# A change to a kernel

A Trainium2 kernel in raw Bass. Each change is traced through the code before it is run; then its result is given, and at the end why.

## The inputs

From the reference program:

~~~python
D_MODEL = 1024
BATCH = 1
SEQ = 2048
DEPTH = 2
M_HEADS = 4
M_DHV = D_MODEL // M_HEADS
M_DHQK = M_DHV // 2
M_QK = M_HEADS * M_DHQK
M_V = M_HEADS * M_DHV
M_PROJ = 2 * M_QK + 2 * M_V + 2 * M_HEADS
CHUNK = 64
CONV_W = 3
N_MLSTM_LAYERS = (DEPTH + 1) // 2
N_CONV_LAYERS = DEPTH // 2
N_EXPERTS = 16
N_GROUPS = 4
EXPERTS_PER_GROUP = N_EXPERTS // N_GROUPS
TOP_K = 2
D_EXPERT = D_MODEL // 2
EPS = 1e-6
kernel_name = "hybrid_mlstm_shortconv_grouped_moe_adaln"
_drawn_inputs = setup_inputs
def setup_inputs(seed: int = 0) -> dict:
    key = jax.random.key(seed)
    ks = jax.random.split(key, 24)
    D = D_MODEL
    f32 = jnp.float32
    nrm = lambda k, shape, s: jax.random.normal(k, shape, f32) * s
    b_gates = jnp.concatenate([
        nrm(ks[7], (N_MLSTM_LAYERS, M_HEADS), 0.1),
        3.0 + nrm(ks[8], (N_MLSTM_LAYERS, M_HEADS), 0.5)], axis=-1)
    return {
        "x": nrm(ks[0], (BATCH, SEQ, D), 1.0),
        "c": nrm(ks[1], (BATCH, D), 1.0),
        "norm1_g": 1.0 + nrm(ks[2], (DEPTH, D), 0.02),
        "norm2_g": 1.0 + nrm(ks[3], (DEPTH, D), 0.02),
        "w_ada": nrm(ks[4], (DEPTH, D, 6 * D), 0.5 * D ** -0.5),
        "b_ada": nrm(ks[5], (DEPTH, 6 * D), 0.02),
        "m_w_in": nrm(ks[6], (N_MLSTM_LAYERS, D, M_PROJ), D ** -0.5),
        "m_b_gates": b_gates,
        "m_norm_g": 1.0 + nrm(ks[9], (N_MLSTM_LAYERS, M_V), 0.02),
        "m_w_out": nrm(ks[10], (N_MLSTM_LAYERS, M_V, D), M_V ** -0.5),
        "c_w_in": nrm(ks[11], (N_CONV_LAYERS, D, 3 * D), D ** -0.5),
        "c_conv_w": nrm(ks[12], (N_CONV_LAYERS, CONV_W, D), CONV_W ** -0.5),
        "c_conv_b": nrm(ks[13], (N_CONV_LAYERS, D), 0.02),
        "c_w_out": nrm(ks[14], (N_CONV_LAYERS, D, D), D ** -0.5),
        "w_router": nrm(ks[15], (D, N_EXPERTS), D ** -0.5),
        "b_router": nrm(ks[16], (N_EXPERTS,), 0.01),
        "e_w_gate": nrm(ks[17], (DEPTH, N_EXPERTS, D, D_EXPERT), D ** -0.5),
        "e_w_up": nrm(ks[18], (DEPTH, N_EXPERTS, D, D_EXPERT), D ** -0.5),
        "e_w_down": nrm(ks[19], (DEPTH, N_EXPERTS, D_EXPERT, D), D_EXPERT ** -0.5),
        "final_g": 1.0 + nrm(ks[20], (D,), 0.02),
    }
def setup_inputs(seed=0):
    import zlib
    import numpy as np
    out = dict(_drawn_inputs(seed))
    spreads = {}
    factors = {'m_norm_g': 3.358, 'c_conv_b': 4.148, 'final_g': 2.956}
    for name, (base, spread) in spreads.items():
        noise = np.random.default_rng([zlib.crc32(name.encode()), seed]).standard_normal(out[name].shape)
        drawn = base * np.exp(spread * noise) if base else spread * noise
        out[name] = __import__('jax').numpy.asarray(drawn.astype(out[name].dtype))
    for name, factor in factors.items():
        out[name] = (out[name] * factor).astype(out[name].dtype)
    return out
~~~

## The kernel

This version passes the check below. Parts that the changes do not touch are left out, as marked.

~~~python
import concourse.bass as bass
from concourse import mybir
from contextlib import ExitStack
F32 = mybir.dt.float32
F32R = mybir.dt.float32r
I32 = mybir.dt.int32
ACT = mybir.ActivationFunctionType
ALU = mybir.AluOpType
AX = mybir.AxisListType
P = 128
D = 1024
T = 2048
KT = D // P
NT = T // P
HALF = 512
NBLK = T // HALF
HEADS = 4
# ... lines 18 to 24 left out
DE = 512
FT = DE // P
# ... lines 27 to 33 left out
class Phase:
# ... lines 35 to 45 left out
    def ps(self, name, shape):
        return self.stack.enter_context(self.nc.psum_tensor(f"{self.name}_{name}", shape, F32))
# ... lines 48 to 52 left out
def split_mm(pe, out, lhs, rhs, start, stop):
    pe.matmul(out, lhs[0], rhs[0], start=start, stop=False)
    pe.matmul(out, lhs[0], rhs[1], start=False, stop=False)
    return pe.matmul(out, lhs[1], rhs[0], start=False, stop=stop)
# ... lines 57 to 80 left out
def adaln(nc, c, w_ada, b_ada, mod_rows, cond, ones, ident):
    with Phase(nc, "ada") as ph:
        ccol = ph.sb("ccol", [P, KT])
        sig = ph.sb("sig", [P, KT])
# ... lines 85 to 87 left out
        psum = ph.ps("psum", [P, ADA_FIRST, D])
# ... lines 89 to 91 left out
        sig_ready = ph.sem("sig_ready")
# ... lines 93 to 99 left out
        with ph.block() as block:
# ... lines 101 to 113 left out
            def _(pool):
                pool.memset(ones[:, :], 1.0).then_inc(ones_ready, 1)
                pool.memset(ident[:, :], 0.0).then_inc(id0, 1)
                pool.wait_ge(id0, 1)
                pool.affine_select(out=ident[:, :], in_=ident[:, :], compare_op=ALU.not_equal, fill=1.0,
# ... lines 119 to 121 left out
            def _(act):
                act.wait_ge(c_in, 16)
                act.activation(sig[:, :], ccol[:, :], ACT.Sigmoid).then_inc(sig_ready, 1)
            @block.vector
            def _(dve):
                dve.wait_ge(sig_ready, 1)
                dve.tensor_tensor(cond[:, :], ccol[:, :], sig[:, :], ALU.mult).then_inc(cond_ready, 1)
# ... lines 129 to 143 left out
            def _(pe):
                pe.wait_ge(ones_ready, 1)
                for g in range(ADA_FIRST):
                    pe.wait_ge(mac, (g + 1) * KT)
                    for h in range(2):
                        last = pe.matmul(psum[0:1, g, h * HALF:(h + 1) * HALF], ones[:, 0:1],
                                         acc[:, g, h * HALF:(h + 1) * HALF], start=True, stop=True)
                    last.then_inc(sum_ready, 1)
def in_proj(nc, layer, x_src, x_dst, norm_g, mod_rows, w_in, out_t, ident, combine=None, gates=None, conv=None, blank=None, ada=None):
    with Phase(nc, f"in{layer}") as ph:
        u_hi = ph.sb("u_hi", [P, KT, T], F32R)
        u_lo = ph.sb("u_lo", [P, KT, T], F32R)
        w_raw = ph.sb("w_raw", [P, RING, KT, P])
        w_hi = ph.sb("w_hi", [P, RING, KT, P], F32R)
        w_lo = ph.sb("w_lo", [P, RING, KT, P], F32R)
        work = ph.sb("work", [P, (11 if combine else 9) * D])
        junk = ph.sb("junk", [P, D])
        view = lambda at, n: work[:, at * D:(at + n) * D]
# ... lines 162 to 176 left out
        psum_t = ph.ps("psum_t", [P, RING, D])
        psum_o = ph.ps("psum_o", [P, NBLK, HALF])
# ... lines 179 to 251 left out
        UM, HI, LO = (-1, -2, -3) if combine else (0, -1, -1)
        with ph.block() as block:
# ... lines 254 to 323 left out
            def _(pool):
                pool.memset(mhalf[:, :], -0.5).then_inc(const_ready, 1)
                pool.wait_ge(const_ready, 1)
                def gather(n, s, count):
# ... lines 328 to 330 left out
                    for j, dst in enumerate((row_a, row_b)):
                        pool.indirect_dma_start(dst[:, s, :], None, ys, bass.IndirectOffsetOnAxis(ap=idx[:, s, j:j + 1], axis=0)).then_inc(rows_in[s], 16)
# ... lines 333 to 373 left out
            def _(act):
# ... lines 375 to 381 left out
                def split_w(blocks, loaded, s):
# ... lines 383 to 385 left out
                    act.activation(w_hi[:, s, :, :], w_raw[:, s, :, :], ACT.Copy).then_inc(w_hi_ready, 1)
                def weigh(i, s, n):
                    act.wait_ge(rows_in[slot(s, n)], 32 * uses(i, s, n))
                    act.wait_ge(wts_ready, upto(i, s, n))
                    act.activation(row_a[:, slot(s, n), :], row_a[:, slot(s, n), :], ACT.Copy, scale=wts[:, slot(s, n), 0:1]).then_inc(ra_ready, 1)
                def step(i, s):
# ... lines 392 to 398 left out
                    if live(i, s, HI):
                        act.wait_ge(tr_done, upto(i, s, HI))
                        act.activation(u_hi[:, :, bass.ds((i * RING + (s + HI)) * P, P)],
                                       psum_t[:, slot(s, HI), :].rearrange("p (k t) -> p k t", k=KT), ACT.Copy).then_inc(hi_done, 1)
# ... lines 403 to 408 left out
                if gates:
                    act.wait_ge(gw_in, 32)
                    act.activation(gw_hi[:, :, :], gw_raw[:, :, :], ACT.Copy).then_inc(gw_ready, 1)
# ... lines 412 to 415 left out
                def body(i, q, more):
                    if conv:
                        if q % 3 == 0:
                            j = q // 3
                            for b in range(NBLK):
                                act.wait_ge(y_ready, i * (2 * NBLK) + NBLK * j + b + 1)
                                act.wait_ge(blk_done, i * (CH * NBLK) + NBLK * q + b + 1)
                                act.activation(c_rows[:, b * HALF:(b + 1) * HALF], psum_o[:, b, :], ACT.Copy).then_inc(ev_act, 1)
                    else:
                        act.wait_ge(out_done[q % RING], 16 * i + 16)
                        for b in range(NBLK):
                            act.wait_ge(blk_done, i * (CH * NBLK) + NBLK * q + b + 1)
                            act.activation(stage[:, q % RING, b * HALF:(b + 1) * HALF], psum_o[:, b, :], ACT.Copy).then_inc(ev_act, 1)
# ... lines 429 to 436 left out
                if gates:
                    for b in range(NBLK):
                        act.wait_ge(blk_done, NCHUNK * NBLK + b + 1)
                        act.activation(gate_rows[0:8, b * HALF:(b + 1) * HALF], psum_o[0:8, b, :], ACT.Identity, bias=gbias[0:8, 0:1]).then_inc(gates_ev, 1)
            @block.vector
            def _(dve):
# ... lines 443 to 451 left out
                def split_w(n1, s):
                    dve.wait_ge(w_hi_ready, n1)
                    dve.tensor_tensor(w_lo[:, s, :, :], w_raw[:, s, :, :], w_hi[:, s, :, :].bitcast(F32), ALU.subtract).then_inc(w_lo_ready, 1)
                def low(i, s):
                    if live(i, s, LO):
                        dve.wait_ge(hi_done, upto(i, s, LO + RING))
                        dst = bass.ds((i * RING + (s + LO)) * P, P)
                        dve.tensor_tensor(u_lo[:, :, dst], psum_t[:, slot(s, LO), :].rearrange("p (k t) -> p k t", k=KT),
                                          u_hi[:, :, dst].bitcast(F32), ALU.subtract).then_inc(lo_done, 1)
# ... lines 461 to 492 left out
                if gates:
                    dve.wait_ge(gw_ready, 1)
                    dve.tensor_tensor(gw_lo[:, :, :], gw_raw[:, :, :], gw_hi[:, :, :].bitcast(F32), ALU.subtract).then_inc(gw_ready, 1)
# ... lines 496 to 501 left out
                def body(i, q, more):
                    if conv:
# ... lines 504 to 507 left out
                        if kind == 1:
                            for b in range(NBLK):
                                cs, at = c_rows[:, b * HALF:(b + 1) * HALF], b * HALF
                                dve.wait_ge(ev_act, n0 + (NBLK + b + 1))
                                dve.wait_ge(blk_done, i * (CH * NBLK) + NBLK * q + b + 1)
                                dve.tensor_tensor(z_rows[:, 2 + at:2 + at + HALF], cs, psum_o[:, b, :], ALU.mult).then_inc(z_ready, 1)
                            for b in range(NBLK):
                                cs, at = c_rows[:, b * HALF:(b + 1) * HALF], b * HALF
# ... lines 516 to 518 left out
                                dve.tensor_scalar(cs, z_rows[:, 2 + at:2 + at + HALF], tap[:, j, 2:3], tap[:, j, 3:4],
                                                  ALU.mult, ALU.add).then_inc(zc_ready, 1)
                                for m, o in ((1, 1), (0, 0)):
                                    dve.wait_ge(zc_ready, i * (2 * NBLK * 3) + 3 * (NBLK * j + b) + 2 - m)
                                    dve.scalar_tensor_tensor(out=cs, in0=z_rows[:, o + at:o + at + HALF], scalar=tap[:, j, m:m + 1],
                                                             in1=cs, op0=ALU.mult, op1=ALU.add).then_inc(zc_ready, 1)
                        if kind == 2:
                            dve.wait_ge(out_done[j], 16 * i + 16)
                            dve.wait_ge(zc_ready, i * (2 * NBLK * 3) + 3 * NBLK * (j + 1))
                            for b in range(NBLK):
                                dve.wait_ge(blk_done, i * (CH * NBLK) + NBLK * q + b + 1)
                                dve.tensor_tensor(stage[:, j, b * HALF:(b + 1) * HALF], c_rows[:, b * HALF:(b + 1) * HALF], psum_o[:, b, :],
# ... lines 531 to 558 left out
            def _(pe):
                with pe.Fori(0, NT // RING) as i:
                    for s in range(RING):
# ... lines 562 to 565 left out
                        for k in range(KT):
                            last = pe.transpose(psum_t[:, s, k * P:(k + 1) * P], u[:, s, k * P:(k + 1) * P], ident[:, :])
                        last.then_inc(tr_done, 1)
                pe.wait_ge(hi_done, NT + RING)
                pe.wait_ge(lo_done, NT + RING)
                def block_of(b, rows, wh, wl):
                    ts = slice(b * HALF, (b + 1) * HALF)
                    for k in range(KT):
                        last = split_mm(pe, psum_o[0:rows, b, :], (wh[:, k, :], wl[:, k, :]),
                                        (u_hi[:, k, ts], u_lo[:, k, ts]), k == 0, k == KT - 1)
                    last.then_inc(blk_done, 1)
                    return last
                def body(i, q):
                    pe.wait_ge(w_lo_ready, i * CH + (q + 1))
                    for b in range(NBLK):
# ... lines 581 to 590 left out
                        block_of(b, P, w_hi[:, q % RING], w_lo[:, q % RING])
                with pe.Fori(0, LOOPED) as i:
                    for q in range(CH):
                        body(i, q)
                    if ada:
                        pe.wait_ge(mac, i * KT + (KT + RING))
                        pe.wait_ge(row_ready, i + 1)
                        for h in range(2):
                            hs = slice(h * HALF, (h + 1) * HALF)
                            last = pe.matmul(psum_t[0:1, 0, hs], ones[:, 0:1], ada_acc[:, hs], start=True, stop=True)
                        last.then_inc(sum_ready, 1)
# ... lines 602 to 609 left out
def mlstm(nc, proj_t, gates_t, gate_d, norm_g, h_t, ident):
    HC = HEADS * NT
    V1 = DV + 1
    SCALE = float(DQK) ** -0.5
    with Phase(nc, "rec") as ph:
# ... lines 615 to 654 left out
        ps_k = ph.ps("ps_k", [P, HEADS, P])
        ps_v = ph.ps("ps_v", [P, KT, P])
        ps_s = ph.ps("ps_s", [P, HEADS, P])
        ps_n = ph.ps("ps_n", [P, RING, HALF])
        ps_c = ph.ps("ps_c", [P, RING, HALF])
# ... lines 660 to 699 left out
        sig_ready = ph.sem("sig_ready")
# ... lines 701 to 704 left out
        with ph.block() as block:
# ... lines 706 to 751 left out
            def _(pool):
# ... lines 753 to 763 left out
                def step(i, s):
# ... lines 765 to 767 left out
                    if live(i, s):
                        pool.wait_ge(sig_ready, upto(i, s))
# ... lines 770 to 776 left out
            def _(act):
# ... lines 778 to 792 left out
                def prepare(i, s, n):
                    q = slot(s, n)
                    act.wait_ge(v_tr, upto(i, s, n))
                    act.activation(val[:, q, :, 0:DV], ps_v[:, :, :].rearrange("p (h a) d -> p h (a d)", h=HEADS), ACT.Copy).then_inc(val_ready, 1)
                    act.wait_ge(masked, upto(i, s, n))
                    act.activation(arg[:, :, :], arg[:, :, :], ACT.Exp).then_inc(exp_ready, 1)
                def evacuate(i, s):
                    act.wait_ge(h_tr, upto(i, s))
                    for h in range(HEADS):
# ... lines 802 to 804 left out
                        act.activation(numer[:, s, h, :], ps_n[:, h % RING, 0:V1], ACT.Copy).then_inc(num_ev, 1)
# ... lines 806 to 818 left out
            def _(dve):
# ... lines 820 to 825 left out
                dve.scalar_tensor_tensor(out=lf[:, :], in0=gf[:, :], scalar=0.0, in1=tmp[:, :], op0=ALU.min, op1=ALU.subtract).then_inc(pre, 1)
# ... lines 827 to 829 left out
                dve.tensor_tensor(g[:, :], gi[:, :], b[:, :], ALU.subtract).then_inc(pre, 1)
# ... lines 831 to 867 left out
                def update(i, s):
                    dve.wait_ge(tanh_ready, upto(i, s))
                    dve.tensor_scalar(sgate[:, s, :, :], sgate[:, s, :, :], 0.5, 0.5, ALU.mult, ALU.add).then_inc(sig_ready, 1)
# ... lines 871 to 913 left out
            def _(pe):
# ... lines 915 to 917 left out
                for a, src in enumerate((g, wk, enm)):
                    last = pe.transpose(ps_s[:, a, 0:HC], src[:, :], ident[0:HC, 0:HC])
                last.then_inc(tok_tr, 1)
                def prepare(i, s, n, first=False):
# ... lines 922 to 926 left out
                    for h in range(HEADS):
                        last = pe.transpose(ps_k[:, h, :], pt[:, q, HEADS + h, :], ident[:, :])
                    last.then_inc(k_tr, 1)
                    for h in range(HEADS):
                        last = pe.matmul(ps_s[:, h, :], pt[:, q, HEADS + h, :], pt[:, q, h, :], start=True, stop=True)
                    last.then_inc(s_done, 1)
# ... lines 933 to 935 left out
                    for r in range(KT):
                        last = pe.transpose(ps_v[:, r, :], pt[:, q, KT + r, :], ident[:, :])
                    last.then_inc(v_tr, 1)
# ... lines 939 to 951 left out
                def transpose_out(i, s, n):
                    pe.wait_ge(hn_ready, upto(i, s, n))
                    pe.wait_ge(val_ready, upto(i, s, 1) if live(i, s, 1) else NT)
                    for r in range(KT):
                        last = pe.transpose(ps_v[:, r, :], numer[:, slot(s, n), r // 2, (r % 2) * P:(r % 2 + 1) * P], ident[:, :])
                    last.then_inc(h_tr, 1)
# ... lines 958 to 969 left out
def out_proj(nc, layer, h_t, w_out, x_src, x_dst, u_dst, norm_g, mod_rows, w_router, logits, ident):
    WS = 4
    with Phase(nc, f"out{layer}") as ph:
        w_raw = ph.sb("w_raw", [P, WS, D])
        w_hi = ph.sb("w_hi", [P, KT, D], F32R)
        w_lo = ph.sb("w_lo", [P, KT, D], F32R)
# ... lines 976 to 984 left out
        u_hi = ph.sb("u_hi", [P, KT, P], F32R)
        u_lo = ph.sb("u_lo", [P, KT, P], F32R)
# ... lines 987 to 993 left out
        psum_o = ph.ps("psum_o", [P, RING, D])
        psum_t = ph.ps("psum_t", [P, D])
        psum_r = ph.ps("psum_r", [P, RING, E])
# ... lines 997 to 1007 left out
        gated = ph.sem("gated")
# ... lines 1009 to 1025 left out
        with ph.block() as block:
            @block.sync
            def _(sp):
# ... lines 1029 to 1040 left out
                for g, dst in ((2, gate_b), (3, shift_b), (4, scale_b)):
                    sp.dma_start(dst[:, :], rowcast(mod_rows[MOD_L * layer + g:MOD_L * layer + g + 1, :])).then_inc(mod_in, 16)
# ... lines 1043 to 1085 left out
            def _(act):
# ... lines 1087 to 1090 left out
                def split_h(products, loaded, s):
# ... lines 1092 to 1094 left out
                    act.activation(h_hi[:, s, :, :], h_raw[:, s, :, :], ACT.Copy).then_inc(h_hi_ready, 1)
                split_h(None, 16, 0)
                for k in range(KT):
                    act.wait_ge(w_in[k % WS], 16 * (k // WS + 1))
                    act.activation(w_hi[:, k, :], w_raw[:, k % WS, :], ACT.Copy).then_inc(w_hi_ready, 1)
# ... lines 1100 to 1102 left out
                act.activation(wr_hi[:, :, :], wr_raw[:, :, :], ACT.Copy).then_inc(w_hi_ready, 1)
                def logits_of(i, s, n):
                    act.wait_ge(r_done, upto(i, s, n))
                    act.activation(logits[:, bass.ds(i * RING + (s + n), 1), :].rearrange("p a e -> p (a e)"),
                                   psum_r[:, s, :], ACT.Copy).then_inc(logits_ready, 1)
                def split_u(i, s, n):
                    act.wait_ge(tr_done, upto(i, s, n))
                    act.activation(u_hi[:, :, :], psum_t[:, :].rearrange("p (k t) -> p k t", k=KT), ACT.Copy).then_inc(u_hi_ready, 1)
# ... lines 1111 to 1134 left out
            def _(dve):
                def split_h(n1, s):
                    dve.wait_ge(h_hi_ready, n1)
                    dve.tensor_tensor(h_lo[:, s, :, :], h_raw[:, s, :, :], h_hi[:, s, :, :].bitcast(F32), ALU.subtract).then_inc(h_lo_ready, 1)
                split_h(1, 0)
                for k in range(KT):
                    dve.wait_ge(w_hi_ready, k + 1)
                    dve.tensor_tensor(w_lo[:, k, :], w_raw[:, k % WS, :], w_hi[:, k, :].bitcast(F32), ALU.subtract).then_inc(w_lo_ready, 1)
# ... lines 1143 to 1149 left out
                dve.tensor_tensor(wr_lo[:, :, :], wr_raw[:, :, :], wr_hi[:, :, :].bitcast(F32), ALU.subtract).then_inc(w_lo_ready, 1)
                def residual(i, s):
# ... lines 1152 to 1154 left out
                    dve.tensor_tensor(xo[:, s, :], psum_o[:, s, :], gate_b[:, :], ALU.mult).then_inc(gated, 1)
                    dve.wait_ge(gated, n)
                    dve.wait_ge(x_in[s], 16 * i + 16)
                    dve.tensor_tensor(xo[:, s, :], xo[:, s, :], xin[:, s, :], ALU.add).then_inc(xo_ready, 1)
                def split_u(i, s, n):
                    dve.wait_ge(u_hi_ready, upto(i, s, n))
                    dve.tensor_tensor(u_lo[:, :, :], psum_t[:, :].rearrange("p (k t) -> p k t", k=KT), u_hi[:, :, :].bitcast(F32), ALU.subtract).then_inc(u_lo_ready, 1)
# ... lines 1162 to 1185 left out
            def _(pe):
                def project(i, s, h, first=False):
                    if h == 0:
                        pe.wait_ge(h_lo_ready, upto(i, s))
                        if not first:
                            pe.wait_ge(gated, upto(i, s, -RING))
                    hs = slice(h * HALF, (h + 1) * HALF)
                    for k in range(KT):
                        if first and s == 0 and h == 0:
                            pe.wait_ge(w_lo_ready, k + 1)
                        last = split_mm(pe, psum_o[:, s, hs], (h_hi[:, s, k, :], h_lo[:, s, k, :]),
                                        (w_hi[:, k, hs], w_lo[:, k, hs]), k == 0, k == KT - 1)
                    if h == 1:
                        last.then_inc(mm_done, 1)
                def transpose_u(i, s, n, slot):
                    pe.wait_ge(u_ready, upto(i, s, n))
                    pe.wait_ge(u_lo_ready, upto(i, s, n - 1))
                    for k in range(KT):
                        last = pe.transpose(psum_t[:, k * P:(k + 1) * P], u[:, slot, k * P:(k + 1) * P], ident[:, :])
                    last.then_inc(tr_done, 1)
                def logit(i, s, n):
                    pe.wait_ge(u_lo_ready, upto(i, s, n))
                    pe.wait_ge(logits_ready, upto(i, s, n))
                    for k in range(KT):
                        last = split_mm(pe, psum_r[:, s, :], (u_hi[:, k, :], u_lo[:, k, :]), (wr_hi[:, k, :], wr_lo[:, k, :]), k == 0, k == KT - 1)
                    last.then_inc(r_done, 1)
# ... lines 1212 to 1217 left out
                for k in range(KT):
                    last = pe.transpose(psum_t[:, k * P:(k + 1) * P], u[:, 0, k * P:(k + 1) * P], ident[:, :])
                last.then_inc(tr_done, 1)
# ... lines 1221 to 1229 left out
def routing(nc, layer, logits, b_router, pos, pair_w, starts, tok_idx):
    with Phase(nc, f"rt{layer}") as ph:
# ... lines 1232 to 1240 left out
        before = ph.sb("before", [P, P])
# ... lines 1242 to 1265 left out
        ps_rank = ph.ps("ps_rank", [P, NT, E])
        ps_tot = ph.ps("ps_tot", [P, NT, E])
        ps_tab = ph.ps("ps_tab", [P, MAX_TILES])
# ... lines 1269 to 1277 left out
        with ph.block() as block:
# ... lines 1279 to 1296 left out
            def _(dve):
# ... lines 1298 to 1311 left out
                dve.tensor_tensor(work[:, :, :], logits[:, :, :], over_e(col[:, :]), ALU.subtract).then_inc(centred, 1)
                dve.wait_ge(exp_ready, 1)
                link(dve.tensor_reduce(col[:, :], work[:, :, :], AX.X, ALU.add))
                link(dve.reciprocal(rec[:, :], col[:, :]))
                link(dve.tensor_tensor(probs[:, :, :], work[:, :, :], over_e(rec[:, :]), ALU.mult))
                link(dve.tensor_tensor(sel[:, :, :], probs[:, :, :], brb[:, :].unsqueeze(1).to_broadcast([P, NT, E]), ALU.add))
                pair = sel[:, :, :].rearrange("p t (g a b) -> p (t g a) b", g=GROUPS, a=2)
                link(dve.tensor_tensor(sums[:, :, :].rearrange("p g a -> p (g a)"), pair[:, :, 0], pair[:, :, 1], ALU.add))
                link(dve.tensor_tensor(maxs[:, :, :].rearrange("p g a -> p (g a)"), pair[:, :, 0], pair[:, :, 1], ALU.max))
                flat = gs[:, :, :].rearrange("p t g -> p (t g)")
                link(dve.tensor_tensor(flat, maxs[:, :, 0], maxs[:, :, 1], ALU.add))
                link(dve.tensor_tensor(flat, flat, sums[:, :, 0], ALU.max))
                link(dve.tensor_tensor(flat, flat, sums[:, :, 1], ALU.max))
                def first_max(out, x, n):
                    wide = lambda c: c.unsqueeze(2).to_broadcast([P, NT, n])
                    link(dve.tensor_reduce(col[:, :], x, AX.X, ALU.max))
                    link(dve.tensor_tensor(out, x, wide(col[:, :]), ALU.is_equal))
                    link(dve.tensor_tensor(out, out, rev[:, 0:n].unsqueeze(1).to_broadcast([P, NT, n]), ALU.mult))
                    link(dve.tensor_reduce(col[:, :], out, AX.X, ALU.max))
                    link(dve.tensor_tensor(out, out, wide(col[:, :]), ALU.is_equal))
                first_max(ing[:, :, :], gs[:, :, :], GROUPS)
                link(dve.tensor_scalar(ing[:, :, :], ing[:, :, :], 1.0, BIG, ALU.subtract, ALU.mult))
                link(dve.tensor_tensor(sel[:, :, :].rearrange("p t (g a) -> p (t g) a", g=GROUPS), sel[:, :, :].rearrange("p t (g a) -> p (t g) a", g=GROUPS),
                                       ing[:, :, :].rearrange("p t g -> p (t g)").unsqueeze(2).to_broadcast([P, NT * GROUPS, PER_G]), ALU.add))
                first_max(oh[:, 0, :, :], sel[:, :, :], E)
                link(dve.scalar_tensor_tensor(out=sel[:, :, :], in0=oh[:, 0, :, :], scalar=-4.0 * BIG, in1=sel[:, :, :], op0=ALU.mult, op1=ALU.add))
                first_max(oh[:, 1, :, :], sel[:, :, :], E)
                dve.tensor_tensor(mask[:, :, :], oh[:, 0, :, :], oh[:, 1, :, :], ALU.add).then_inc(mask_ready, 1)
                for j in range(2):
                    link(dve.tensor_tensor(work[:, :, :], probs[:, :, :], oh[:, j, :, :], ALU.mult))
                    link(dve.tensor_reduce(pair_w[:, j, :], work[:, :, :], AX.X, ALU.add))
                link(dve.tensor_tensor(col[:, :], pair_w[:, 0, :], pair_w[:, 1, :], ALU.add))
                link(dve.reciprocal(rec[:, :], col[:, :]))
                for j in range(2):
                    link(dve.tensor_tensor(pair_w[:, j, :], pair_w[:, j, :], rec[:, :], ALU.mult))
                dve.wait_ge(counted, 1)
                link(dve.tensor_copy(tot[:, :, :], ps_tot[:, :, :].rearrange("p t e -> p e t")))
                et = lambda x: x[:, :, :].rearrange("p e t -> p (e t)")
                link(dve.tensor_tensor_scan(et(incl), et(reset), et(tot), 0.0, ALU.mult, ALU.add))
                link(dve.tensor_tensor(tot[:, :, :], incl[:, :, :], tot[:, :, :], ALU.subtract))
                link(dve.tensor_tensor(gt[:, :, :], incl[:, :, NT - 1:NT].to_broadcast([P, E, NT]), thr[:, :].unsqueeze(1).to_broadcast([P, E, NT]), ALU.is_gt))
                link(dve.tensor_reduce(tiles[:, :], gt[:, :, :], AX.X, ALU.add))
                link(dve.tensor_scalar(tiles[:, :], tiles[:, :], 1.0, None, ALU.max))
                link(dve.memset(ends[:, 0:1], 0.0))
                link(dve.tensor_tensor_scan(ends[:, 1:E + 1], ones[:, 0:E], tiles[:, :], 0.0, ALU.mult, ALU.add))
                link(dve.tensor_copy(starts[0:1, :], ends[0:1, :]))
                link(dve.tensor_scalar(base[:, :], ends[:, 0:E], float(P), None, ALU.mult))
                link(dve.tensor_tensor(slot[:, :, :], ps_rank[:, :, :], tot[:, :, :].rearrange("p e t -> p t e"), ALU.add))
                link(dve.tensor_tensor(slot[:, :, :], slot[:, :, :], base[:, :].unsqueeze(1).to_broadcast([P, NT, E]), ALU.add))
                for j in range(2):
                    link(dve.tensor_tensor(work[:, :, :], slot[:, :, :], oh[:, j, :, :], ALU.mult))
                    link(dve.tensor_reduce(posf[:, j, :], work[:, :, :], AX.X, ALU.add))
                link(dve.tensor_copy(ai[:, :, :], posf[:, :, :]))
                link(dve.tensor_scalar(ai[:, :, :], ai[:, :, :], 7, None, ALU.arith_shift_right))
                link(dve.tensor_copy(af[:, :, :], ai[:, :, :]))
                link(dve.scalar_tensor_tensor(out=bf[:, :, :], in0=af[:, :, :], scalar=-float(P), in1=posf[:, :, :], op0=ALU.mult, op1=ALU.add))
                link(dve.tensor_scalar(pos[:, :, :], posf[:, :, :], float(P), None, ALU.add))
                pairs = lambda x: x[:, :, :].rearrange("p j t -> p (j t)").unsqueeze(2)
                link(dve.tensor_tensor(ob[:, :, :], io128[:, :].unsqueeze(1).to_broadcast([P, 2 * NT, P]), pairs(bf).to_broadcast([P, 2 * NT, P]), ALU.is_equal))
                link(dve.tensor_tensor(oa[:, :, :], io128[:, 0:MAX_TILES].unsqueeze(1).to_broadcast([P, 2 * NT, MAX_TILES]),
                                       pairs(af).to_broadcast([P, 2 * NT, MAX_TILES]), ALU.is_equal))
                for j in range(2):
                    link(dve.tensor_tensor(oa[:, j * NT:(j + 1) * NT, :], oa[:, j * NT:(j + 1) * NT, :], tid[:, :].unsqueeze(2).to_broadcast([P, NT, MAX_TILES]), ALU.mult))
                dve.sem_inc(hot_ready, 1)
                dve.wait_ge(tab_done, 1)
                dve.tensor_copy(tok_idx[:, :], ps_tab[:, :])
            @block.tensor
            def _(pe):
                pe.wait_ge(iota_ready, 6)
                pe.wait_ge(mask_ready, 1)
                flat = mask[:, :, :].rearrange("p t e -> p (t e)")
                pe.matmul(ps_rank[:, :, :].rearrange("p t e -> p (t e)"), before[:, :], flat, start=True, stop=True)
                pe.matmul(ps_tot[:, :, :].rearrange("p t e -> p (t e)"), ones[:, :], flat, start=True, stop=True).then_inc(counted, 1)
                pe.wait_ge(hot_ready, 1)
                for m in range(2 * NT):
                    last = pe.matmul(ps_tab[:, :], ob[:, m, :], oa[:, m, :], start=(m == 0), stop=(m == 2 * NT - 1))
                last.then_inc(tab_done, 1)
def experts(nc, layer, u_src, w_gate, w_up, w_down, starts, tok_idx, ys, ident):
    WG = 4
# ... lines 1391 to 1396 stand in the diff
        w_lo = ph.sb("w_lo", [P, NCH, D], F32R)
        idx = ph.sb("idx", [P, 1], I32)
        rows = ph.sb("rows", [P, D])
        u_hi = ph.sb("u_hi", [P, KT, P], F32R)
        u_lo = ph.sb("u_lo", [P, KT, P], F32R)
        sig = ph.sb("sig", [P, DE])
        a = ph.sb("a", [P, DE])
        a_hi = ph.sb("a_hi", [P, FT, P], F32R)
        a_lo = ph.sb("a_lo", [P, FT, P], F32R)
        out = ph.sb("out", [P, D])
        ps_u = ph.ps("ps_u", [P, D])
        ps_g = ph.ps("ps_g", [P, 2, DE])
        ps_a = ph.ps("ps_a", [P, DE])
        ps_o = ph.ps("ps_o", [P, D])
        raw_in = [ph.sem(f"raw_in{s}") for s in range(RAW)]
        whi_ready = ph.sem("whi_ready")
        wlo_ready = ph.sem("wlo_ready")
        idx_ready = ph.sem("idx_ready")
        rows_in = ph.sem("rows_in")
        passed = ph.sem("passed")
        tr_done = ph.sem("tr_done")
        uhi_ready = ph.sem("uhi_ready")
        ulo_ready = ph.sem("ulo_ready")
        gate_done = ph.sem("gate_done")
        up_done = ph.sem("up_done")
        sig_ready = ph.sem("sig_ready")
        gated = ph.sem("gated")
        a_ready = ph.sem("a_ready")
        at_done = ph.sem("at_done")
        ahi_ready = ph.sem("ahi_ready")
        alo_ready = ph.sem("alo_ready")
        down_done = ph.sem("down_done")
        out_ready = ph.sem("out_ready")
        out_done = ph.sem("out_done")
        def bounds(eng, e):
            return (eng.value_load(starts[0:1, bass.ds(e, 1)], min_val=0, max_val=MAX_TILES - 1),
                    eng.value_load(starts[0:1, bass.ds(e + 1, 1)], min_val=1, max_val=MAX_TILES - 1))
        with ph.block() as block:
            @block.sync
            def _(sp):
                def load(e, c, first):
                    if c < 2 * WG:
                        w = w_gate if c < WG else w_up
                        k = 2 * (c % WG)
                        src = w[layer, bass.ds(e, 1), k * P:(k + 2) * P, :].rearrange("a (k p) n -> p (a k) n", p=P)
                        dst = w_raw[:, c % RAW, :].rearrange("p (k n) -> p k n", k=2)
                    else:
                        f = c - 2 * WG
                        src = w_down[layer, bass.ds(e, 1), f * P:(f + 1) * P, :].rearrange("a p n -> p (a n)")
                        dst = w_raw[:, c % RAW, :]
                    if not first:
                        sp.wait_ge(wlo_ready, e * NCH + (c - RAW + 1))
                    sp.dma_start(dst, src).then_inc(raw_in[c % RAW], 16)
                for c in range(NCH):
                    load(0, c, c < RAW)
                with sp.Fori(1, E) as e:
                    for c in range(NCH):
                        load(e, c, False)
            @block.gpsimd
            def _(pool):
                pool.memset(out[:, :], 0.0).then_inc(idx_ready, 1)
                def fetch(t):
                    pool.tensor_copy(idx[:, :], tok_idx[:, bass.ds(t, 1)]).then_inc(idx_ready, 1)
                    pool.wait_ge(idx_ready, t + 2)
                    stand(pool, passed)
                    pool.indirect_dma_start(rows[:, :], None, u_src, bass.IndirectOffsetOnAxis(ap=idx[:, 0:1], axis=0)).then_inc(rows_in, 16)
                    pool.wait_ge(rows_in, t * 16 + 16)
                    pool.wait_ge(tr_done, t + 1)
                fetch(0)
                with pool.Fori(0, E) as e:
                    first, end = bounds(pool, e)
                    with pool.Fori(first, end) as t:
                        fetch(t + 1)
            @block.scalar
            def _(act):
                act.sem_inc(out_done, 16)
                def split_w(e, c):
                    act.wait_ge(raw_in[c % RAW], e * (16 * NCH // RAW) + 16 * (c // RAW + 1))
                    act.activation(w_hi[:, c, :], w_raw[:, c % RAW, :], ACT.Copy).then_inc(whi_ready, 1)
                def split_u(t):
                    act.wait_ge(tr_done, t + 1)
                    act.activation(u_hi[:, :, :].rearrange("p k t -> p (k t)"), ps_u[:, :], ACT.Copy).then_inc(uhi_ready, 1)
                def store(t):
                    act.wait_ge(down_done, t + 1)
                    act.wait_ge(out_done, t * 16 + 16)
                    act.activation(out[:, :], ps_o[:, :], ACT.Copy).then_inc(out_ready, 1)
                    act.wait_ge(out_ready, t + 1)
                    act.dma_start(ys[bass.ds(t * P, P), :], out[:, :]).then_inc(out_done, 16)
                split_u(0)
                for c in range(NCH):
                    split_w(0, c)
                def tile(t):
# ... lines 1489 to 1496 stand in the diff
                    with act.Fori(first, end) as t:
                        tile(t)
                    for c in range(NCH):
                        if c == 2 * WG:
                            act.wait_ge(down_done, end + 1)
                        split_w(e + 1, c)
                first, end = bounds(act, E - 1)
                with act.Fori(first, end) as t:
                    tile(t)
                store(end)
                act.wait_ge(out_done, end * 16 + 32)
                stand(act, passed)
            @block.vector
            def _(dve):
                def split_w(e, c):
                    dve.wait_ge(whi_ready, e * NCH + (c + 1))
                    dve.tensor_tensor(w_lo[:, c, :], w_raw[:, c % RAW, :], w_hi[:, c, :].bitcast(F32), ALU.subtract).then_inc(wlo_ready, 1)
                def split_u(t):
                    dve.wait_ge(uhi_ready, t + 1)
                    dve.tensor_tensor(u_lo[:, :, :].rearrange("p k t -> p (k t)"), ps_u[:, :], u_hi[:, :, :].rearrange("p k t -> p (k t)").bitcast(F32),
                                      ALU.subtract).then_inc(ulo_ready, 1)
                split_u(0)
                for c in range(NCH):
                    split_w(0, c)
                def tile(t):
# ... lines 1522 to 1532 stand in the diff
                    with dve.Fori(first, end) as t:
                        tile(t)
                    for c in range(NCH):
                        split_w(e + 1, c)
                first, end = bounds(dve, E - 1)
                with dve.Fori(first, end) as t:
                    tile(t)
            @block.tensor
            def _(pe):
                def transpose_rows(t):
                    pe.wait_ge(rows_in, t * 16 + 16)
# ... lines 1544 to 1576 stand in the diff
                last.then_inc(down_done, 1)
                transpose_rows(0)
                with pe.Fori(0, E) as e:
                    first, end = bounds(pe, e)
                    with pe.Fori(first, end) as t:
                        tile(e, t)
def final(nc, x_src, ys, pos, pair_w, gate_row, final_g, out):
    with Phase(nc, "fin") as ph:
        xin = ph.sb("xin", [P, RING, D])
        row_a = ph.sb("row_a", [P, RING, D])
        row_b = ph.sb("row_b", [P, RING, D])
        yo = ph.sb("yo", [P, RING, D])
        gate_b = ph.sb("gate_b", [P, D])
        fg_b = ph.sb("fg_b", [P, D])
        ssq = ph.sb("ssq", [P, RING])
        rstd = ph.sb("rstd", [P, RING])
        mhalf = ph.sb("mhalf", [P, 1])
        junk = ph.sb("junk", [P, D])
        idx = ph.sb("idx", [P, RING, 2], I32)
        wts = ph.sb("wts", [P, RING, 2])
        vec_in = ph.sem("vec_in")
        const_ready = ph.sem("const_ready")
        x_in = [ph.sem(f"x_in{s}") for s in range(RING)]
        rows_in = [ph.sem(f"rows_in{s}") for s in range(RING)]
        idx_ready = ph.sem("idx_ready")
        wts_ready = ph.sem("wts_ready")
        ra_ready = ph.sem("ra_ready")
        rb_ready = ph.sem("rb_ready")
        mix_ready = ph.sem("mix_ready")
        x2_ready = ph.sem("x2_ready")
        ssq_ready = ph.sem("ssq_ready")
        var_ready = ph.sem("var_ready")
        rstd_ready = ph.sem("rstd_ready")
        passed = ph.sem("passed")
        y_ready = ph.sem("y_ready")
        y_out = [ph.sem(f"y_out{s}") for s in range(RING)]
        UM = -1
        with ph.block() as block:
            @block.sync
            def _(sp):
                def load(n, s):
                    sp.dma_start(xin[:, s, :], x_src[bass.ds(n * P, P), :]).then_inc(x_in[s], 16)
                def step(i, s):
                    if live(i, s, UM):
                        q = slot(s, UM)
                        sp.wait_ge(y_ready, upto(i, s, UM))
                        if live(i, s, UM + RING):
                            load(i * RING + (s + UM + RING), q)
                        sp.dma_start(out[0, bass.ds((i * RING + (s + UM)) * P, P), :], yo[:, q, :]).then_inc(y_out[q], 16)
                for s in range(RING):
                    load(s, s)
                sp.dma_start(gate_b[:, :], rowcast(gate_row)).then_inc(vec_in, 16)
                sp.dma_start(fg_b[:, :], final_g.rearrange("(a d) -> a d", a=1).to_broadcast([P, D])).then_inc(vec_in, 16)
                skewed(sp, step)
                for s in range(RING):
                    sp.wait_ge(y_out[s], 16 * (NT // RING + 1))
            @block.gpsimd
            def _(pool):
                pool.memset(mhalf[:, :], -0.5).then_inc(const_ready, 1)
                pool.wait_ge(const_ready, 1)
                def gather(n, s, count):
                    pool.tensor_copy(idx[:, s, :], pos[:, :, bass.ds(n, 1)].rearrange("p j a -> p (j a)")).then_inc(idx_ready, 1)
                    pool.wait_ge(idx_ready, count)
                    stand(pool, passed)
                    for j, dst in enumerate((row_a, row_b)):
                        pool.indirect_dma_start(dst[:, s, :], None, ys, bass.IndirectOffsetOnAxis(ap=idx[:, s, j:j + 1], axis=0)).then_inc(rows_in[s], 16)
                def step(i, s):
                    if live(i, s, RING):
                        pool.wait_ge(x2_ready, upto(i, s))
                        gather(i * RING + (s + RING), s, upto(i, s, RING))
                    if live(i, s):
                        pool.wait_ge(ssq_ready, upto(i, s, 1))
                        stand(pool, passed)
                        pool.tensor_scalar(rstd[:, s:s + 1], ssq[:, s:s + 1], 1.0 / D, EPS, ALU.mult, ALU.add).then_inc(var_ready, 1)
                        pool.wait_ge(var_ready, upto(i, s))
                        pool.tensor_tensor(rstd[:, s:s + 1], rstd[:, s:s + 1], mhalf[:, 0:1], ALU.pow).then_inc(rstd_ready, 1)
                for s in range(RING):
                    gather(s, s, s + 1)
                skewed(pool, step)
            @block.scalar
            def _(act):
# ... lines 1658 to 1660 left out
                def weigh(i, s, n):
                    act.wait_ge(rows_in[slot(s, n)], 32 * uses(i, s, n))
                    act.wait_ge(wts_ready, upto(i, s, n))
                    act.activation(row_a[:, slot(s, n), :], row_a[:, slot(s, n), :], ACT.Copy, scale=wts[:, slot(s, n), 0:1]).then_inc(ra_ready, 1)
# ... lines 1665 to 1700 left out
def trunk(nc, x, c, norm1_g, norm2_g, w_ada, b_ada, m_w_in, m_b_gates, m_norm_g, m_w_out,
# ... lines 1702 to 1712 left out
    with ExitStack() as ctx:
        sb = lambda name, shape, dt=F32: ctx.enter_context(nc.sbuf_tensor(name, shape, dt))
        ident = sb("ident", [P, P])
# ... lines 1716 to 1722 left out
        adaln(nc, c, w_ada, b_ada, mod_rows, cond, ones, ident)
        for layer in range(2):
            if layer == 0:
                in_proj(nc, 0, x[0, :, :], None, norm1_g, mod_rows, m_w_in[0, :, :], proj_t, ident, gates=(m_b_gates, gates_t), blank=ys,
                        ada=(w_ada, b_ada, cond, ones))
                mlstm(nc, proj_t, gates_t, gate_d, m_norm_g, h_t, ident)
                out_proj(nc, 0, h_t, m_w_out[0, :, :], x[0, :, :], x1, u2, norm2_g, mod_rows, w_router, logits, ident)
            else:
                in_proj(nc, 1, x1, x2, norm1_g, mod_rows, c_w_in[0, :, :], h_t, ident,
                        combine=(ys, pos, pair_w, mod_rows[MOD_L - 1:MOD_L, :]), conv=(c_conv_w, c_conv_b))
                out_proj(nc, 1, h_t, c_w_out[0, :, :], x2, x1, u2, norm2_g, mod_rows, w_router, logits, ident)
            routing(nc, layer, logits, b_router, pos, pair_w, starts, tok_idx)
            experts(nc, layer, u2, e_w_gate, e_w_up, e_w_down, starts, tok_idx, ys, ident)
# ... lines 1736 to 1752 left out
~~~

## The check

Each version is built for the chip and then run in the instruction-level simulator with its race detector on. The run must end, and the outputs must be finite and agree with the reference within bounds. A version can fail by a data race, a semaphore race, a deadlock, NaN or inf, wrong values, a read of memory that it has not written, or a refusal by the build. The simulator fills memory that was never written with NaN and refuses most reads of bytes that still belong to an earlier tile.

## Change 1, to the kernel above

~~~diff
--- before.py
+++ after.py
@@ -1391,6 +1391,7 @@
     WD = 4
     NCH = 2 * WG + WD
     RAW = 6
+    AH = DE // 2
     with Phase(nc, f"ex{layer}") as ph:
         w_raw = ph.sb("w_raw", [P, RAW, D])
         w_hi = ph.sb("w_hi", [P, NCH, D], F32R)
@@ -1489,8 +1490,9 @@
                     act.wait_ge(gate_done, t + 1)
                     act.activation(sig[:, :], ps_g[:, 0, :], ACT.Sigmoid).then_inc(sig_ready, 1)
                     store(t)
-                    act.wait_ge(at_done, t + 1)
-                    act.activation(a_hi[:, :, :].rearrange("p f t -> p (f t)"), ps_a[:, :], ACT.Copy).then_inc(ahi_ready, 1)
+                    for h in range(2):
+                        act.wait_ge(at_done, t * 2 + (h + 1))
+                        act.activation(a_hi[:, 2 * h:2 * h + 2, :].rearrange("p f t -> p (f t)"), ps_a[:, AH * h:AH * (h + 1)], ACT.Copy).then_inc(ahi_ready, 1)
                     split_u(t + 1)
                 with act.Fori(0, E - 1) as e:
                     first, end = bounds(act, e)
@@ -1522,11 +1524,15 @@
                     dve.wait_ge(sig_ready, t + 1)
                     dve.tensor_tensor(sig[:, :], sig[:, :], ps_g[:, 0, :], ALU.mult).then_inc(gated, 1)
                     dve.wait_ge(gated, t + 1)
-                    dve.wait_ge(up_done, t + 1)
-                    dve.tensor_tensor(a[:, :], sig[:, :], ps_g[:, 1, :], ALU.mult).then_inc(a_ready, 1)
-                    dve.wait_ge(ahi_ready, t + 1)
-                    dve.tensor_tensor(a_lo[:, :, :].rearrange("p f t -> p (f t)"), ps_a[:, :], a_hi[:, :, :].rearrange("p f t -> p (f t)").bitcast(F32),
-                                      ALU.subtract).then_inc(alo_ready, 1)
+                    for h in range(2):
+                        hs = slice(AH * h, AH * (h + 1))
+                        dve.wait_ge(up_done, t * 2 + (h + 1))
+                        dve.tensor_tensor(a[:, hs], sig[:, hs], ps_g[:, 1, hs], ALU.mult).then_inc(a_ready, 1)
+                    for h in range(2):
+                        hs, fs = slice(AH * h, AH * (h + 1)), slice(2 * h, 2 * h + 2)
+                        dve.wait_ge(ahi_ready, t * 2 + (h + 1))
+                        dve.tensor_tensor(a_lo[:, fs, :].rearrange("p f t -> p (f t)"), ps_a[:, hs], a_hi[:, fs, :].rearrange("p f t -> p (f t)").bitcast(F32),
+                                          ALU.subtract).then_inc(alo_ready, 1)
                     split_u(t + 1)
                 with dve.Fori(0, E - 1) as e:
                     first, end = bounds(dve, e)
@@ -1544,33 +1550,40 @@
                     for k in range(KT):
                         last = pe.transpose(ps_u[:, k * P:(k + 1) * P], rows[:, k * P:(k + 1) * P], ident[:, :])
                     last.then_inc(tr_done, 1)
-                def up_or_gate(e, which, t):
+                def up_or_gate(e, which, at, n):
                     for k in range(KT):
                         c = which * WG + k // 2
-                        if k % 2 == 0:
+                        if k % 2 == 0 and at == 0:
                             pe.wait_ge(wlo_ready, e * NCH + (c + 1))
-                        ws = slice((k % 2) * DE, (k % 2 + 1) * DE)
-                        last = split_mm(pe, ps_g[:, which, :], (u_hi[:, k, :], u_lo[:, k, :]), (w_hi[:, c, ws], w_lo[:, c, ws]), k == 0, k == KT - 1)
+                        ws = slice((k % 2) * DE + at, (k % 2) * DE + at + n)
+                        last = split_mm(pe, ps_g[:, which, at:at + n], (u_hi[:, k, :], u_lo[:, k, :]), (w_hi[:, c, ws], w_lo[:, c, ws]), k == 0, k == KT - 1)
+                    return last
+                def transpose_a(t, h):
+                    pe.wait_ge(a_ready, t * 2 + (h + 1))
+                    for f in range(2 * h, 2 * h + 2):
+                        last = pe.transpose(ps_a[:, f * P:(f + 1) * P], a[:, f * P:(f + 1) * P], ident[:, :])
+                    last.then_inc(at_done, 1)
+                def down(e, t, h):
+                    pe.wait_ge(alo_ready, t * 2 + (h + 1))
+                    for o in range(2):
+                        os = slice(o * HALF, (o + 1) * HALF)
+                        for f in range(2 * h, 2 * h + 2):
+                            c = 2 * WG + f
+                            if o == 0:
+                                pe.wait_ge(wlo_ready, e * NCH + (c + 1))
+                            last = split_mm(pe, ps_o[:, os], (a_hi[:, f, :], a_lo[:, f, :]), (w_hi[:, c, os], w_lo[:, c, os]), f == 0, f == FT - 1)
                     return last
                 def tile(e, t):
                     pe.wait_ge(ulo_ready, t + 1)
-                    up_or_gate(e, 0, t).then_inc(gate_done, 1)
-                    up_or_gate(e, 1, t).then_inc(up_done, 1)
+                    up_or_gate(e, 0, 0, DE).then_inc(gate_done, 1)
+                    for h in range(2):
+                        up_or_gate(e, 1, h * AH, AH).then_inc(up_done, 1)
+                    transpose_a(t, 0)
                     transpose_rows(t + 1)
-                    pe.wait_ge(a_ready, t + 1)
-                    for f in range(FT):
-                        last = pe.transpose(ps_a[:, f * P:(f + 1) * P], a[:, f * P:(f + 1) * P], ident[:, :])
-                    last.then_inc(at_done, 1)
-                    pe.wait_ge(alo_ready, t + 1)
+                    transpose_a(t, 1)
                     pe.wait_ge(out_ready, t + 1)
-                    for h in range(2):
-                        hs = slice(h * HALF, (h + 1) * HALF)
-                        for f in range(FT):
-                            c = 2 * WG + f
-                            if h == 0:
-                                pe.wait_ge(wlo_ready, e * NCH + (c + 1))
-                            last = split_mm(pe, ps_o[:, hs], (a_hi[:, f, :], a_lo[:, f, :]), (w_hi[:, c, hs], w_lo[:, c, hs]), f == 0, f == FT - 1)
-                    last.then_inc(down_done, 1)
+                    down(e, t, 0)
+                    down(e, t, 1).then_inc(down_done, 1)
                 pe.wait_ge(idx_ready, 1)
                 for h in range(2):
                     last = pe.matmul(ps_o[:, h * HALF:(h + 1) * HALF], ident[:, :], out[:, h * HALF:(h + 1) * HALF], start=True, stop=True)
~~~

### Trace

1. The diff, hunk by hunk.
- `AH = DE // 2` gives 256.
- ACT `tile`: one copy of `ps_a` into `a_hi` becomes two, on columns 0:256 and 256:512, with waits `at_done >= 2t+h+1`. `ahi_ready` rises twice per tile.
- DVE `tile`: the product into `a` is halved with waits on `up_done`, and the `a_lo` subtract is halved with waits on `ahi_ready`. `a_ready` and `alo_ready` rise twice.
- PE: `up_or_gate` takes `at, n`. Up runs as two groups in `ps_g[:, 1, :]`. `transpose_a` and `down` are halved, and `transpose_rows(t+1)` moves between the transposes of `a`. `out_ready` is now waited before `down`.

2. PSUM layout. `ps_u` is 4 KiB (2 banks). `ps_g` is [2, 512] fp32, so `which` 0 and 1 are one 2 KiB bank each. `ps_a` is one bank and `ps_o` two. That makes 7 banks, unchanged. The halves of `ps_g[:, 1, :]` share one bank, and so do the halves of `ps_a`. All use 128 partitions, hence all four quadrants.

3. Counts, with t=0. PE gives `up_done` 1 and 2; DVE waits for 1 and 2. `a_ready` reaches 1 and 2; PE waits for 1 in `transpose_a(0,0)` and 2 in `transpose_a(0,1)`. `at_done` 1, 2 matches ACT; `ahi_ready` 1, 2 matches DVE; `alo_ready` 1, 2 matches `down`. With t=5, each pair is 11 and 12. With t = end-1 = 38, say, they are 77 and 78. `gate_done`, `down_done`, `tr_done` and `ulo_ready` still rise once per tile. Each has one incrementing engine here, so the counts agree.

4. Do the waits form a cycle? PE at t=0 does gate, up h0, up h1, then waits `a_ready >= 1`. DVE needs `sig_ready`, which ACT gives after `gate_done`, and then `up_done`. PE next calls `transpose_rows(1)`, waiting `rows_in >= 32`; the pool's `fetch(1)` needs only `tr_done >= 1` from the earlier fetch. ACT's `store(0)` needs `down_done >= 1`, supplied by the printed preliminary matmul into `ps_o`, and then gives `out_ready` 1. PE's wait `out_ready >= 1` is met. ACT's halves follow the PE transposes, DVE's follow ACT's, and `down` follows DVE. No wait depends on itself.

5. Accumulation bits in `down`. For h=0: o=0 runs f=0 (start) and f=1 in one `ps_o` bank, and o=1 does the same in the other bank. For h=1, f=2 and 3 add without start, with stop at f=3. Only one group is open per bank, so no start clears another's partial sum. `down(e, t, 0)` waits for wlo chunks 8 and 9, `down(e, t, 1)` for 10 and 11, each at its o=0. These sums are right.

6. Up halves: does the second start spoil the first half? Its `k == 0` clears the written bits of the whole bank, but group h0 ended at `k == KT - 1`, and data are kept. The slices are right: k=3, at=256 takes w_hi columns 768:1024, and the output takes 256:512. The omitted weight wait for `at != 0` is covered by the h0 pass over the same chunks.

7. Who uses the bank of `ps_g[:, 1, :]` between the two up groups? PE order is: the h0 group, 8×3 matmuls, increment `up_done` to 2t+1; then at once the h1 group, 24 matmuls writing `ps_g[:, 1, 256:512]`, with no wait before it. DVE waits `up_done >= t * 2 + 1` and runs `dve.tensor_tensor(a[:, hs], sig[:, hs], ps_g[:, 1, hs], ...)`, reading columns 0:256 of that same bank. Does anything order this read against the h1 writes? The next PE wait on DVE is `a_ready` in `transpose_a(t, 0)`, after h1 has been issued. DVE's next wait, `up_done >= 2t+2`, comes after its own read. Nothing orders them.

8. Does it overlap in time? `gate_done` precedes the whole h0 group, which is 24 matmuls of 256 columns. ACT's sigmoid and DVE's gated product of 512 columns may finish during it or shortly after. H1 is another 24 matmuls of the same width, so at t=0 the DVE read can fall within it. Fp32r speed is not stated, but order is absent whatever the timing. The Trainium skill's PSUM page says that accesses by two different engines to one bank and quadrant together raise `PSUM_COLLISION`, disjoint columns included, and that the hardware does not arbitrate. Before the change, one `up_done` after all 512 columns ordered this read. This is a bank conflict.

9. The same question for `ps_a`. `transpose_a(t, 0)` raises `at_done` to 2t+1, and ACT copies `ps_a[:, 0:256]`. PE goes through `transpose_rows(t+1)` and then writes `ps_a[:, 256:512]` after `a_ready >= 2t+2`. That semaphore comes from DVE's product and says nothing about ACT's copy. If ACT is delayed in `store(t)`, the copy lands on the second transposes. There is a second pair: DVE's h0 subtract reads `ps_a[:, 0:256]` after `ahi_ready >= 2t+1`, beside ACT's h1 read of `ps_a[:, 256:512]`. DVE's h0 subtract is also unordered with PE's h1 transposes. These are also one-bank meetings without order.

10. Reuse across tiles. `a` for t+1 is written after `up_done >= 2t+3`, which follows the transposes of tile t in PE order. `a_hi` at t+1 needs `at_done >= 2t+3`, issued after `down(t)`. `sig` at t+1 follows `gate_done` t+2, after PE waited for `alo_ready >= 2t+2`, and DVE produced that after both reads of `sig`. `ps_o` is protected by `out_ready`. `u_hi` at t+1 follows `tr_done`, incremented after both up groups. Matmuls complete in program order, so these hold.

11. Weight reuse: ACT's `split_w(e + 1, c)` for c<8 follows the tile's last `at_done`, hence after gate and up. For c>=8 it waits `down_done >= end + 1`. DVE's `w_lo` follows `whi_ready`. Both hold.

12. Operands: every new AP starts on a fp32 boundary, PSUM outputs are fp32, and each product or subtract has one PSUM input. No refusal is visible.

13. Weighing. The arithmetic is right and no cycle of waits exists. The faults are unordered accesses in one PSUM bank: first DVE's read of `ps_g[:, 1, 0:256]` against PE's h1 group in tile 0, then the `ps_a` pairs. The addresses are disjoint, so a detector that looked only at bytes would let it through; the check's race class names bank conflicts. The forecast is a data race, in the form of a bank conflict, first met at `ps_g[:, 1, :]`.

Verdict before the run: it fails with a data race (chance of passing: 19 in 100).

### Result

The version failed with a data race.

~~~text
PsumBankConflict: PSUM bank conflict (core 0): DVE READ(ex0_ps_g) and the earlier PE WRITE(ex0_ps_g) both use PSUM bank 3, partitions 0-31, and nothing orders them: the earlier instruction is PE instruction #4527 and engine DVE is only synchronized with PE instructions through #4503.
Prior Instruction I-4556 :  PE Matmult out=[dt.float32@ex0_ps_g_set+768:[[1024, 128], [1, 256]]] in=[dt.float32r@ex0_w_hi_set+7936:[[12288, 128], [1, 256]], dt.float32r@ex0_u_lo_set+896:[[1024, 128], [1, 128]]] start_tensor_calc=False stop_tensor_calc=True tile_size=(128, 128) tile_position=(0, 0)  update:S[ex0_up_done]++1
Current Instruction I-4289 : DVE TensorTensor wait:S[ex0_up_done]>=R[DVE_tmp_4286] out=[dt.float32@ex0_a_set:[[512, 128], [1, 256]]] in=[dt.float32@ex0_sig_set:[[512, 128], [1, 256]], dt.float32@ex0_ps_g_set+512:[[1024, 128], [1, 256]]] op=AluOpType.mult  update:S[ex0_a_ready]++1
~~~

## Trying a fix

Step 7 found it: DVE I-4289 reads `ps_g` from offset 512 in bank 3; PE #4527 ends the 24 matmuls after synchronized #4503, writing from 768. Step 9 covers `ps_a`. Each half needs its own bank; a two-bank `ps_a` serves both uses, ordered by existing waits.

~~~diff
--- before.py
+++ after.py
@@ -1407,6 +1407,6 @@
         out = ph.sb("out", [P, D])
         ps_u = ph.ps("ps_u", [P, D])
-        ps_g = ph.ps("ps_g", [P, 2, DE])
-        ps_a = ph.ps("ps_a", [P, DE])
+        ps_g = ph.ps("ps_g", [P, 1, DE])
+        ps_a = ph.ps("ps_a", [P, 2, DE])
         ps_o = ph.ps("ps_o", [P, D])
         raw_in = [ph.sem(f"raw_in{s}") for s in range(RAW)]
@@ -1493,5 +1493,5 @@
                     for h in range(2):
                         act.wait_ge(at_done, t * 2 + (h + 1))
-                        act.activation(a_hi[:, 2 * h:2 * h + 2, :].rearrange("p f t -> p (f t)"), ps_a[:, AH * h:AH * (h + 1)], ACT.Copy).then_inc(ahi_ready, 1)
+                        act.activation(a_hi[:, 2 * h:2 * h + 2, :].rearrange("p f t -> p (f t)"), ps_a[:, h, 0:AH], ACT.Copy).then_inc(ahi_ready, 1)
                     split_u(t + 1)
                 with act.Fori(0, E - 1) as e:
@@ -1528,9 +1528,9 @@
                         hs = slice(AH * h, AH * (h + 1))
                         dve.wait_ge(up_done, t * 2 + (h + 1))
-                        dve.tensor_tensor(a[:, hs], sig[:, hs], ps_g[:, 1, hs], ALU.mult).then_inc(a_ready, 1)
+                        dve.tensor_tensor(a[:, hs], sig[:, hs], ps_a[:, h, 0:AH], ALU.mult).then_inc(a_ready, 1)
                     for h in range(2):
-                        hs, fs = slice(AH * h, AH * (h + 1)), slice(2 * h, 2 * h + 2)
+                        fs = slice(2 * h, 2 * h + 2)
                         dve.wait_ge(ahi_ready, t * 2 + (h + 1))
-                        dve.tensor_tensor(a_lo[:, fs, :].rearrange("p f t -> p (f t)"), ps_a[:, hs], a_hi[:, fs, :].rearrange("p f t -> p (f t)").bitcast(F32),
+                        dve.tensor_tensor(a_lo[:, fs, :].rearrange("p f t -> p (f t)"), ps_a[:, h, 0:AH], a_hi[:, fs, :].rearrange("p f t -> p (f t)").bitcast(F32),
                                           ALU.subtract).then_inc(alo_ready, 1)
                     split_u(t + 1)
@@ -1551,5 +1551,5 @@
                         last = pe.transpose(ps_u[:, k * P:(k + 1) * P], rows[:, k * P:(k + 1) * P], ident[:, :])
                     last.then_inc(tr_done, 1)
-                def up_or_gate(e, which, at, n):
+                def up_or_gate(e, which, at, n, dst):
                     for k in range(KT):
                         c = which * WG + k // 2
@@ -1557,10 +1557,10 @@
                             pe.wait_ge(wlo_ready, e * NCH + (c + 1))
                         ws = slice((k % 2) * DE + at, (k % 2) * DE + at + n)
-                        last = split_mm(pe, ps_g[:, which, at:at + n], (u_hi[:, k, :], u_lo[:, k, :]), (w_hi[:, c, ws], w_lo[:, c, ws]), k == 0, k == KT - 1)
+                        last = split_mm(pe, dst, (u_hi[:, k, :], u_lo[:, k, :]), (w_hi[:, c, ws], w_lo[:, c, ws]), k == 0, k == KT - 1)
                     return last
                 def transpose_a(t, h):
                     pe.wait_ge(a_ready, t * 2 + (h + 1))
                     for f in range(2 * h, 2 * h + 2):
-                        last = pe.transpose(ps_a[:, f * P:(f + 1) * P], a[:, f * P:(f + 1) * P], ident[:, :])
+                        last = pe.transpose(ps_a[:, h, (f % 2) * P:(f % 2 + 1) * P], a[:, f * P:(f + 1) * P], ident[:, :])
                     last.then_inc(at_done, 1)
                 def down(e, t, h):
@@ -1576,7 +1576,7 @@
                 def tile(e, t):
                     pe.wait_ge(ulo_ready, t + 1)
-                    up_or_gate(e, 0, 0, DE).then_inc(gate_done, 1)
+                    up_or_gate(e, 0, 0, DE, ps_g[:, 0, :]).then_inc(gate_done, 1)
                     for h in range(2):
-                        up_or_gate(e, 1, h * AH, AH).then_inc(up_done, 1)
+                        up_or_gate(e, 1, h * AH, AH, ps_a[:, h, 0:AH]).then_inc(up_done, 1)
                     transpose_a(t, 0)
                     transpose_rows(t + 1)
~~~

Each half now has its own bank. In it, `a_ready` orders the up product's read before the transposes, `ahi_ready` orders ACT before DVE, and `alo_ready` orders the subtract before the next tile's up group. Seven banks are still used and no count changes. The new risk is the shared use of `ps_a`, where one missing order would corrupt values or conflict again; the existing waits appear to cover every pair. A fault hidden elsewhere is possible but unlikely. Chance of passing: 90 in 100.

The patched version passed the check.

The run confirms that the patched version passes the check; it was not run on a chip. The patch cures the fault. It adds no wait and keeps both halves and the new PE order, because the existing waits already order the two uses of each `ps_a` bank. The `ps_a` pairs of step 9 were mended in the same patch, so no run tested the `ps_g` or `ps_a` part alone.

## Why change 1 failed

The rule comes from the message and the Trainium skill's PSUM page: two engines may not touch one bank and quadrant at once, even at disjoint columns. In the passing kernel a single `up_done` followed all 512 columns, and a single `at_done` followed all four transposes of `a`.

A chip would be exposed too. The skill says that colliding reads mostly return wrong data. Whether the accesses overlap in a given run depends on timing, which was not measured.

The trace in hindsight. Step 7 decided it, and it rests on printed lines. One remark is false: step 13 says that the check's race class names bank conflicts, but the printed check lists only a data race and a semaphore race. The result reports the bank conflict as a data race, so the forecast stands. Step 8 left the timing open, and the result shows that missing order suffices for the checker. Step 9's `ps_a` pairs follow from the code, but no message names them; the patched version does not have them, since `ps_a[:, h, 0:AH]` puts the halves in different banks. Step 4 rests partly on a left-out line: `tr_done >= 1` is the only printed wait on another engine ahead of the gather of `fetch(1)`, since the pool's own copy raises `idx_ready` and its own DMA raises `rows_in`, but the body of `stand(pool, passed)` is left out.

To carry over. When one PSUM result is split into halves with a semaphore each so that a reader can start early, check that the halves lie in different banks or in different 32-partition quadrants, or that the writer waits for the reader before the second half.
